# A change to a kernel

A Trainium2 kernel in Tile. Each change is traced through the code before it is run; then its result is given, and at the end why.

## The inputs

From the reference program:

~~~python
D_MODEL = 1024
BATCH = 1
SEQ = 512
DEPTH = 2
GRID_W = 64
CTX_LEN = 256
N_MIXERS = 3
EPS = 1e-6
N_HEADS = 16
N_KV_HEADS = 4
HEAD_DIM = D_MODEL // N_HEADS
Q_PER_KV = N_HEADS // N_KV_HEADS
QKV_DIM = (N_HEADS + 2 * N_KV_HEADS) * HEAD_DIM
ROPE_THETA = 10000.0
Q_BLOCK = 128
POOL_WINDOWS = (2, 4, 8, 16)
POOL_GROUP = D_MODEL // len(POOL_WINDOWS)
SSM_D_INNER = 2 * D_MODEL
SSM_HEAD_DIM = 64
SSM_HEADS = SSM_D_INNER // SSM_HEAD_DIM
SSM_GROUPS = 4
SSM_HPG = SSM_HEADS // SSM_GROUPS
SSM_STATE = 128
SSM_CONV = 4
SSM_CHUNK = 128
SSM_GN = SSM_GROUPS * SSM_STATE
SSM_CONV_DIM = SSM_D_INNER + 2 * SSM_GN
SSM_IN_DIM = SSM_D_INNER + SSM_CONV_DIM + 2 * SSM_HEADS
DT_MIN = 0.001
DT_MAX = 0.1
MOE_GROUPS = 4
MOE_EXPERTS_PER_GROUP = 8
MOE_EXPERTS = MOE_GROUPS * MOE_EXPERTS_PER_GROUP
MOE_TOPK = 2
MOE_HIDDEN = 512
MOE_BLOCK = 256
N_ATTN_LAYERS = (DEPTH + 2) // N_MIXERS
N_POOL_LAYERS = (DEPTH + 1) // N_MIXERS
N_SSM_LAYERS = DEPTH // N_MIXERS
~~~

The reference program's inputs, by name, type and shape:

~~~text
x: float32 [1, 512, 1024]
c: float32 [1, 1024]
ctx: float32 [1, 256, 1024]
c_ctx: float32 [1024]
w_ada: float32 [2, 1024, 6144]
b_ada: float32 [2, 6144]
norm_mix_g: float32 [2, 1024]
norm_ffn_g: float32 [2, 1024]
final_norm_g: float32 [1024]
attn_w_qkv: float32 [1, 1024, 1536]
attn_w_o: float32 [1, 1024, 1024]
attn_q_norm_g: float32 [1, 64]
attn_k_norm_g: float32 [1, 64]
pool_w: float32 [1, 4, 256, 256]
pool_scale: float32 [1, 1024]
ssm_w_in: float32 [0, 1024, 5184]
ssm_conv_w: float32 [0, 4, 3072]
ssm_conv_b: float32 [0, 3072]
ssm_dt_bias: float32 [0, 2, 32]
ssm_a_log: float32 [0, 2, 32]
ssm_d: float32 [0, 2, 32]
ssm_norm_g: float32 [0, 2048]
ssm_w_out: float32 [0, 2048, 1024]
moe_w_router_group: float32 [2, 1024, 4]
moe_w_router_expert: float32 [2, 1024, 32]
moe_w_gate_up: float32 [2, 32, 1024, 1024]
moe_w_down: float32 [2, 32, 512, 1024]
~~~

## The kernel

This version passes the check below. Parts that the changes do not touch are left out, as marked.

~~~python
from collections import deque
from contextlib import ExitStack
import numpy as np
import concourse.bass as bass
import concourse.tile as tile
from concourse import bacc, mybir
from concourse.bass import ds
from concourse.bass_utils import run_bass_kernel_spmd
F32 = mybir.dt.float32
F32R = mybir.dt.float32r
BF16 = mybir.dt.bfloat16
I32 = mybir.dt.int32
# ... lines 13 to 16 left out
D = 1024
KD = D // 128
SEQ = 512
NT = SEQ // 128
# ... lines 21 to 23 left out
HD = 64
# ... lines 25 to 39 left out
RING = 12
# ... lines 41 to 54 left out
def make_consts():
    c = np.zeros((128, NCONST), np.float32)
# ... lines 57 to 80 left out
class Stream:
# ... lines 82 to 86 left out
    def add(self, src, shape, key=None):
        self.todo.append((src, shape, key))
    def fill(self, limit=None):
        if limit is not None:
            self.limit = limit
        while self.todo and self.out < self.limit:
            src, shape, key = self.todo.popleft()
            t = self.pool.tile(shape, F32, tag="s8", name="wt")
            for z, part in enumerate(src if isinstance(src, list) else [src]):
                self.nc.sync.dma_start(t[:, z] if isinstance(src, list) else t, part)
            self.ready.append((key, t))
            self.out += 1
    def get(self, *key):
        while True:
# ... lines 101 to 104 left out
            self.fill(max(self.limit, self.out + 1))
    def done(self, n=1):
        self.out -= n
        self.fill()
# ... lines 109 to 112 left out
def by_two(z):
    return z.rearrange("p (q s k) -> p q k s", s=128, k=2)
def in_two(z):
    return z.rearrange("p (q k s) -> p q k s", s=128, k=2)
class Banks:
    def __init__(self, pool, bufs, names=None):
        self.pool, self.bufs, self.names = pool, bufs, names or {}
    def tile(self, shape, dt, tag=None, name=None, bufs=None):
        tag = self.names.get(tag, tag)
        return self.pool.tile(shape, dt, tag=tag, name=name, bufs=self.bufs[tag])
class Fixed:
    def __init__(self, banks):
        self.tiles = {t: [banks.tile([128, 512], F32, tag=t, name="f" + t) for _ in range(n)] for t, n in banks.bufs.items()}
        self.n = dict.fromkeys(self.tiles, 0)
    def tile(self, shape, dt, tag=None, name=None, bufs=None):
        self.n[tag] += 1
        return self.tiles[tag][self.n[tag] % len(self.tiles[tag])]
class Kernel:
    def __init__(self, tc, a, out, stop=None):
        self.tc, self.nc, self.a, self.out, self.stop = tc, tc.nc, a, out, stop
    def build(self):
        tc, nc, a = self.tc, self.nc, self.a
        with ExitStack() as es:
# ... lines 136 to 144 left out
            self.plan_stream()
            with ExitStack() as sa:
                self.attention_layer(sa)
            with ExitStack() as sm:
                self.mp = pool(sm, "moe", 1)
                self.pm = Banks(pool(sm, "psmoe", 1, space=PSUM),
                                {"g": 1, "u": 1, "t": 1, "y": 2, "ga": 1, "c": 2}, {"tr": "y", "lg": "ga"})
                self.bank = lambda tag: self.pm.tile([128, 512], F32, tag=tag, name="pb")
# ... lines 153 to 166 stand in the diff
    def load_x(self):
        self.xt = [self.big([128, 2, D], F32, "x") for _ in range(2)]
        for j in range(NT):
            self.nc.sync.dma_start(self.x(j), self.a["x"][j * 128:(j + 1) * 128])
    def x(self, j):
        return self.xt[j // 2][:, j % 2]
    def load_consts(self):
        nc, a, cp = self.nc, self.a, self.cp
# ... lines 175 to 180 left out
        self.xc = self.big([128, NC_, D], F32, "xc")
# ... lines 182 to 188 left out
        self.tri_b = cp.tile([128, 128], BF16, name="tri_b")
        self.ones_b = cp.tile([128, 128], BF16, name="ones_b")
        nc.vector.memset(self.ones_b, 1.0)
# ... lines 192 to 198 left out
    def gate_biases(self, i, queue):
        for h, m in enumerate((2, 5)):
            queue.dma_start(self.gates[64 * h:64 * h + 64].rearrange("(j c) n -> j c n", c=32)[:, 0],
                              self.a["b_ada"][i, m * D:(m + 1) * D].rearrange("(j n) -> j n", j=2))
# ... lines 203 to 205 left out
    def plan_stream(self):
        a = self.a
        st = self.st = Stream(self.nc, self.s8)
        def ada(i, b, ks=range(KD)):
            for k in ks:
                st.add(a["w_ada"][i][k * 128:(k + 1) * 128, b * 2048:(b + 1) * 2048], [128, 2048], ("ada", i, b, k))
        def qkv(n):
            for h in range(2):
                st.add(a["attn_w_qkv"][h * 512:(h + 1) * 512, n * 512:(n + 1) * 512].rearrange("(k p) n -> p k n", p=128),
# ... lines 215 to 222 left out
        def out(n, h):
            st.add(a["attn_w_o"][:, 4 * h:4 * h + 4, n * 512:(n + 1) * 512], [128, 4, 512], ("out", n, h))
# ... lines 225 to 232 left out
        def up(i, p):
            if p in ENDS:
                for k in range(KD):
                    st.add([rows2(a["moe_w_gate_up"][i, e], k // 2)[:, k % 2] for e in (2 * p, 2 * p + 1)], [128, 2, D])
                return
            for q in range(4):
                for e in (2 * p, 2 * p + 1):
                    st.add(rows2(a["moe_w_gate_up"][i, e], q), [128, 2, D])
        def down(i, p):
            if p == NPAIR - 1:
                for h in range(2):
                    for q in range(2):
                        st.add([rows2(a["moe_w_down"][i, e], q)[:, :, h * 512:(h + 1) * 512] for e in (2 * p, 2 * p + 1)],
                               [128, 2, 2, 512])
                return
            for q in range(2):
                for e in (2 * p, 2 * p + 1):
                    st.add(rows2(a["moe_w_down"][i, e], q), [128, 2, D])
# ... lines 251 to 270 left out
    def ada_part(self):
        nc = self.nc
        k, j = divmod(self.ada_k, 4)
        if j == 0:
            self.ada_w = self.st.get("ada", *self.ada_ib, k)
        nc.tensor.matmul(self.ada_ps[32 * j:32 * j + 32], self.cond[:, k], self.ada_w[:, j * 512:(j + 1) * 512],
                         start=(k == 0), stop=(k == KD - 1), tile_position=(0, 32 * j))
        if j == 3:
            self.st.done()
# ... lines 280 to 283 left out
    def ada_sums(self, i, b, other=()):
        nc = self.nc
        acc = self.big([128, 2048], F32, "acc")
        self.acc.append(acc)
        for k in range(KD):
            w = self.st.get("ada", i, b, k)
            for j in range(4):
                q = slice(j * 512, (j + 1) * 512)
                if k in other:
                    nc.scalar.activation(w[:, q] if k else acc[:, q], w[:, q], AF.Copy, scale=self.cond[:, k, 0:1])
# ... lines 294 to 299 left out
                if j == 3:
                    self.st.done()
                yield
    def ada_sums2(self, i, b):
        nc = self.nc
        acc = self.big([128, 2048], F32, "acc")
        self.acc.append(acc)
        for k in range(KD):
            w = self.st.get("ada", i, b, k)
            u, v = slice(0, ADA_CUT), slice(ADA_CUT, 2048)
            if k:
                nc.vector.scalar_tensor_tensor(acc[:, u], w[:, u], self.cond[:, k, 0:1], acc[:, u], op0=ALU.mult, op1=ALU.add)
                nc.scalar.activation(w[:, v], w[:, v], AF.Copy, scale=self.cond[:, k, 0:1])
                nc.gpsimd.tensor_tensor(acc[:, v], acc[:, v], w[:, v], op=ALU.add)
            else:
                nc.vector.tensor_scalar(acc[:, u], w[:, u], self.cond[:, k, 0:1], None, op0=ALU.mult)
                nc.scalar.activation(acc[:, v], w[:, v], AF.Copy, scale=self.cond[:, k, 0:1])
            self.st.done()
# ... lines 318 to 328 left out
    def ada_some(self, n):
        for _ in range(n):
            k = next(self.ada, None)
            if k is None:
# ... lines 333 to 343 left out
    def ada_place(self, i, b, rows, tag="tr", no_dve=False):
        nc = self.nc
        eng = nc.gpsimd if no_dve else nc.vector
        if b:
            q = slice(64 * (b - 1), 64 * b)
# ... lines 349 to 389 left out
    def rstd_of(self, ss, n, d, name, fill=None):
# ... lines 391 to 414 left out
    def big(self, shape, dt, name):
        return self.s8.tile(shape, dt, tag="s8", name=name)
    def split(self, w, hi, lo, eng=None):
        self.nc.scalar.activation(hi, w, AF.Copy)
        (eng or self.nc.vector).tensor_tensor(lo, w, hi.bitcast(F32), op=ALU.subtract)
# ... lines 420 to 451 left out
    def project(self, s1):
        nc, a, st, pool, sm, ps, ps3 = self.nc, self.a, self.st, self.pool, self.sm, self.ps, self.ps3
# ... lines 454 to 468 left out
        st.limit = 3
# ... lines 470 to 484 left out
        def scale(js, n, eng, r):
# ... lines 486 to 490 left out
        js = (4, 5)
# ... lines 492 to 509 left out
        def h_make(cond, k):
            tg = f"q{k % 3 + 1}"
            h32 = tp.tile([128, 512], F32, tag=tg, bufs=2, name="h32")
            if cond == 0:
# ... lines 514 to 516 left out
                hi, lo = (hT[z, k // 4][:, k % 4] for z in range(2))
            else:
                hi, lo = (hT[z, 2][:, k:k + 2].rearrange("p k t -> p (k t)") for z in range(2))
# ... lines 520 to 530 left out
        js = range(NT)
# ... lines 532 to 535 left out
        for part in range(2):
# ... lines 537 to 580 left out
        def parted(ch, j, q3, q2, eng=nc.vector):
            if q2 is not None:
                q = q3 if eng is nc.vector else rest[:, 128:128 + 8 * HD].rearrange("p (h d) -> p h d", d=HD)
                eng.tensor_tensor(q, q3, q2, op=ALU.add)
                q3 = q
            hl = ap.tile([128, 8, 2, HD], F32R, name="hl")
            if eng is nc.gpsimd:
                eng.tensor_copy(hl[:, :, 0], q3)
                eng.tensor_tensor(hl[:, :, 1], q3, hl[:, :, 0].bitcast(F32), op=ALU.subtract)
            elif ch < 2:
                self.split(q3, hl[:, :, 0], hl[:, :, 1])
            else:
                self.split(q3[:, :, None, :].to_broadcast([128, NKV, 2, HD]), hl[:, :NKV], hl[:, NKV:])
            return ch, j, hl
# ... lines 595 to 610 left out
        later = []
# ... lines 612 to 628 left out
        def others(n, work):
            def meanwhile():
                if n - 2 in P2:
                    P3[n - 2] = parted(*P2.pop(n - 2))
# ... lines 633 to 661 left out
        N = len(seq)
# ... lines 663 to 665 left out
        hl = parted(*P2.pop(N - 1), nc.gpsimd)
        self.last = lambda: (place(*hl), placed())
        nc.scalar.activation(sm.tile([128, 1], F32, name="warm", bufs=1), self.ones[:, 0:1], AF.Exp)
        self.ada_some(ADA_FIRST)
    def attend(self):
        nc, st, sm, ps, ps3 = self.nc, self.st, self.sm, self.ps, self.ps3
# ... lines 672 to 674 left out
        def scores(n):
            kp, qt, gp, kvl = steps[n]
            P[n] = self.pp.tile([128, 2, NKEY], F32, name="P")
            for g in range(2):
                s = S[n, g] = ps3.tile([128, 1024], F32, tag="S", name="S")
                for n0, n1 in ((0, 512), (512, NKEY)):
                    for part in range(2):
                        nc.tensor.matmul(s[:, n0:n1], self.qT[kp][kvl][:, 2 * gp + g, qt * 128:(qt + 1) * 128],
                                         self.kT[2 * kp + part][:, kvl, n0:n1], start=(part == 0), stop=(part == 1))
# ... lines 684 to 692 left out
        def turn(n, c2):
            if c2 == 0:
                pT[n] = self.big([128, NK, 256], F32, "pT")
# ... lines 696 to 701 left out
        def values(n, cs):
# ... lines 703 to 710 left out
            if gp == 1 and cs[-1] == NK - 1:
                over.append(n // 4)
        def divided(q):
            kp, qt = divmod(q, NT)
            hl = self.ohl[kp, qt // 2][:, :, :, qt % 2 * 128:(qt % 2 + 1) * 128]
            t = R.pop(q)
            nc.vector.tensor_tensor(t[:, 0], o.pop(q), t[:, 1], op=ALU.mult)
            self.split(t[:, 0].rearrange("p (g t) -> p g t", g=4), hl[:, 0], hl[:, 1], nc.gpsimd)
        def inverse(q):
            s = total.pop(q)
            nc.vector.reciprocal(s, s)
            t = self.ap.tile([128, 2, 512], F32, tag="hl", name="on") if q < 7 else self.pp.tile([128, 2, NKEY], F32, name="P")[:, :, :512]
            nc.gpsimd.tensor_copy(t[:, 0].rearrange("p (g e d) -> p g e d", g=4, e=2), s[:, :, :, None].to_broadcast([128, 4, 2, HD]))
# ... lines 724 to 731 left out
        def half_square(j):
            o = self.ap.tile([128, 2, 512], F32, tag="hl", name="ot")
            nc.scalar.activation(o[:, 0], self.x(j)[:, :512], AF.Square, accum_out=self.ssh[0][:, j:j + 1])
        N = len(steps)
        sums = self.ada_sums2(0, 2), self.ada_sums2(1, 0), self.ada_sums(1, 1, (1,))
        out = {}
        for n in range(N + 3):
            if n < N:
                if n % 8 == 0:
                    self.ohl[n // 16, n // 8 % 2] = self.big([128, 2, 4, SEQ // 2], F32R, "ohl")
# ... lines 742 to 744 left out
            if 0 < n <= N:
                d = [turn(n - 1, c2) for c2 in range(2)]
                nc.scalar.activation(*d[0], AF.Copy)
# ... lines 748 to 769 left out
            if N - 9 < n < N:
                st.limit = 2
# ... lines 772 to 798 left out
        st.fill(8)
# ... lines 800 to 802 left out
    def norm_attended(self):
        nc, st, sm, mp, pm, w2 = self.nc, self.st, self.sm, self.mp, self.pm, self.w2
        self.norm_begin()
        self.route_begin()
        r, t = [], {}
        n = 0
        def turn(j, h):
# ... lines 810 to 813 left out
            t[j, h] = mp.tile([128, 512], F32, tag="scat" if n % 3 else "aT", name="xT", bufs=2 if n % 3 else 1)
            n += 1
            nc.scalar.copy(t[j, h], p)
        def add(j, p):
            sl = slice(512, 1024)
            u = mp.tile([128, 512], F32, name="act")
            nc.vector.tensor_mul(u, p, self.gw[:, 0, sl])
            nc.vector.tensor_tensor(self.x(j)[:, sl], self.x(j)[:, sl], u, op=ALU.add)
            u = mp.tile([128, 512], F32, name="act")
            nc.scalar.activation(u, self.x(j)[:, sl], AF.Square, accum_out=self.ssh[1][:, j:j + 1])
        def norm(j, fill=None):
            ss = sm.tile([128, 1], F32, name="ss1")
# ... lines 826 to 844 stand in the diff
            p = pm.tile([128, 512], F32, tag="gu"[j % 2], name="po")
            cut = 4 if j == 1 else 3
            product(j, range(cut), p)
            if j:
                turn(j - 1, 1)
                for h in range(2):
                    self.logits(j - 1, h, t.pop((j - 1, h)))
            turn(j, 0)
            if j:
                hl[j - 1] = self.norm_high(j - 1, r[j - 1])
                self.add_shift(j - 1, r[j - 1])
            if j > 1:
                self.choose(slice(0, 2) if j == 2 else slice(2, 3))
            product(j, range(cut, KD), p)
            add(j, p)
            if j == 1:
                st.fill(10)
            if j < NT - 1:
                norm(j, (lambda: low(j - 1, 0)) if j else None)
                if j:
                    low(j - 1, 1)
            for _ in range(ADA_LAST[3 + j]):
                next(self.sums)
        st.fill(12)
        self.fw = self.gw
        self.row_spread(1, self.fw[:, 0])
        self.rank(range(3))
        self.logits(3, 0, t.pop((3, 0)))
        zeros(4, "c")
        zeros(6, "c")
        turn(3, 1)
        for z in range(2):
            self.one_hot_tile(OH, 0, z)
        norm(3, lambda: low(2, 0))
        gather(4, range(2))
        self.logits(3, 1, t.pop((3, 1)))
        hl[3] = self.norm_high(3, r[3])
        low(2, 1)
        self.one_hot_tile(OH, 0, 2)
        self.add_shift(3, r[3])
        self.choose(slice(3, 4))
        zeros(0, "g")
        zeros(2, "u")
        for k in (6, 0, 2):
            gather(k, range(2))
        for k in (4, 6, 0, 2):
            gather(k, range(2, 3))
        low(3, 0)
        self.rank(range(3, 4))
        self.one_hot_tile(OH, 0, 3)
        self.fullest_of()
        place = self.ada_total(1, 1, True)
        low(3, 1)
        self.spread_two()
        xe = self.big([128, KD, 256], F32, "xe")
        for k in range(0, KD, 2):
            gather(k, range(3, 4), (0,))
# ... lines 902 to 908 stand in the diff
            place()
            yield
        return xe, later()
    def bank(self, tag):
        return self.ps3.tile([128, 512], F32, tag=tag, name="pb")
    def prepare_out(self):
        self.gw = self.big([128, 2, D], F32, "gw")
        self.row_spread(0, self.gw[:, 0])
        self.nc.sync.dma_start(self.gw[:, 1, :NWR], self.a["w_router"][0])
    def row_spread(self, n, to):
        self.nc.sync.dma_start(to, bass.AP(tensor=self.row.tensor, offset=self.row.offset + n * D, ap=[[0, 128], [1, D]]))
# ... lines 920 to 925 left out
    def out_add(self, n, j, p):
        nc = self.nc
        sl = slice(n * 512, (n + 1) * 512)
        t = self.ap.tile([128, 2, 512], F32, tag="hl", name="ot")[:, 0]
        nc.vector.tensor_mul(t, p, self.gw[:, 0, sl])
        nc.vector.tensor_tensor(self.x(j)[:, sl], self.x(j)[:, sl], t, op=ALU.add)
    def router(self, i, dst):
# ... lines 933 to 936 left out
        for k in range(KD):
            nc.tensor.matmul(p[:, :128], B[:, k:k + 1].to_broadcast([128, 128]), self.wr(k), start=(k == 0), stop=(k == KD - 1))
# ... lines 939 to 949 left out
        nc.vector.tensor_tensor(w, w, A[:, :, None].to_broadcast([128, KD, NG + NE]), op=ALU.mult)
    def norm_begin(self):
        self.parts = [[], []]
        self.L = self.sm.tile([128, NT, NG + NE], F32, name="L", bufs=1)
        self.lg = self.bank("lg")
    def norm_high(self, j, r):
        if j % 2 == 0:
            for z in range(2):
                self.parts[z].append(self.big([128, 2, D], F32R, "xnp"))
        hi, lo = (self.parts[z][j // 2][:, j % 2] for z in range(2))
        self.nc.scalar.activation(in_two(hi), by_two(self.x(j)), AF.Copy, scale=r)
        return hi, lo
# ... lines 962 to 976 stand in the diff
            nc.tensor.matmul(self.lg[:, j * 128:(j + 1) * 128], t[:, k * 128:(k + 1) * 128], self.wr(4 * h + k), start=(h + k == 0),
                             stop=(h == 1 and k == 3))
    def add_shift(self, j, r):
        self.nc.vector.scalar_tensor_tensor(self.L[:, j], self.lg[:, j * 128:j * 128 + NG + NE], r, self.bw, op0=ALU.mult,
                                            op1=ALU.add)
    def route_begin(self):
        mp = self.mp
        t = lambda shape, name, dt=F32: mp.tile([128] + shape, dt, name="r_" + name)
        self.m4 = t([NT], "m4")
        self.og, self.both, self.le = t([NT, NG], "og"), t([NT, EPG, NG], "both"), t([NT, EPG], "le")
        self.best = t([NT], "best")
        self.top = [t([NT], f"v{c}") for c in range(2)]
        self.oh8 = [t([NT, EPG], f"oh8{c}") for c in range(2)]
        self.two, self.M = t([NT, EPG], "two"), t([NT, NE], "M", BF16)
        self.oh = [t([NT, NE], f"oh{c}") for c in range(2)]
        self.rk = t([NT, NE], "rk")
        self.fullest = t([1], "fullest", I32)
        self.pr = self.pm.tile([128, 512], F32, tag="t", name="pr")
    def choose(self, js):
        v = self.nc.vector
        n = js.stop - js.start
        b = lambda z, m: z.unsqueeze(len(z.shape)).to_broadcast(list(z.shape) + [m])
        L, og, both, le = self.L[:, js], self.og[:, js], self.both[:, js], self.le[:, js]
        def first(oh, src, best, order, m):
            if n != 2:
                for j in range(n):
                    v.scalar_tensor_tensor(oh[:, j], src[:, j], best[:, j:j + 1], order, op0=ALU.is_ge, op1=ALU.mult)
            else:
                v.tensor_tensor(oh, src, b(best, m), op=ALU.is_ge)
                v.tensor_tensor(oh, oh, order[:, None, :].to_broadcast([128, n, m]), op=ALU.mult)
            s = self.best[:, js]
            v.tensor_reduce(s, oh, axis=AX, op=ALU.max)
            v.tensor_tensor(oh, oh, b(s, m), op=ALU.is_equal)
        G = L[:, :, 0:NG]
        v.tensor_reduce(self.m4[:, js], G, axis=AX, op=ALU.max)
        first(og, G, self.m4[:, js], self.w4, NG)
        v.tensor_tensor(both.rearrange("p j e g -> p j g e"), L[:, :, NG:].rearrange("p j (g e) -> p j g e", g=NG), b(og, EPG),
                        op=ALU.mult)
        v.tensor_reduce(le, both, axis=AX, op=ALU.add)
        for c in range(2):
            top, oh8 = self.top[c][:, js], self.oh8[c][:, js]
            v.tensor_reduce(top, le, axis=AX, op=ALU.max)
            first(oh8, le, top, self.w8, EPG)
            if c == 0:
                v.scalar_tensor_tensor(le, oh8, -BIG, le, op0=ALU.mult, op1=ALU.add)
        two = self.two[:, js]
        v.tensor_add(two, self.oh8[0][:, js], self.oh8[1][:, js])
        self.spread(self.M, two, js)
    def spread(self, to, of, js):
        n = js.stop - js.start
        self.nc.vector.tensor_tensor(to[:, js].rearrange("p j (g e) -> p j g e", g=NG),
                                     of[:, :, None, :].to_broadcast([128, n, NG, EPG]),
                                     self.og[:, js].unsqueeze(3).to_broadcast([128, n, NG, EPG]), op=ALU.mult)
    def rank(self, js):
        nc, pr = self.nc, self.pr
        for j in js:
            for z in range(j + 1):
                nc.tensor.matmul(pr[:, j * NE:(j + 1) * NE], self.tri_b if z == j else self.ones_b, self.M[:, z],
                                 start=(z == 0), stop=(z == j))
        q = slice(js.start, js.stop)
        flat = lambda z: z.rearrange("p a b -> p (a b)")
        nc.vector.scalar_tensor_tensor(flat(self.rk[:, q]), pr[:, js.start * NE:js.stop * NE], 1.0, flat(self.M[:, q]), op0=ALU.add,
                                       op1=ALU.mult)
    def fullest_of(self):
        nc, pr = self.nc, self.pr
        for z in range(NT):
            nc.tensor.matmul(pr[:, NT * NE:(NT + 1) * NE], self.ones_b, self.M[:, z], start=(z == 0), stop=(z == NT - 1))
        nc.vector.tensor_reduce(self.fullest, pr[:, NT * NE:(NT + 1) * NE], axis=AX, op=ALU.max)
# ... lines 1045 to 1056 stand in the diff
        G, top = self.L[:, :, 0:NG], self.top
        pg = t([NT, NG], "pg")
        v.tensor_tensor(pg, G, self.m4[:, :, None].to_broadcast([128, NT, NG]), op=ALU.subtract)
        nc.scalar.activation(pg, pg, AF.Exp)
        gate = t([NT], "gate")
        v.tensor_reduce(gate, pg, axis=AX, op=ALU.add)
        v.reciprocal(gate, gate)
        e2 = t([NT], "e2")
# ... lines 1065 to 1074 left out
        v.tensor_tensor(whl[:, 1], w, whl[:, 0].bitcast(F32), op=ALU.subtract)
        return whl
    def slots(self):
        nc, mp, pm, v = self.nc, self.mp, self.pm, self.nc.vector
        t = lambda shape, name, dt=F32: mp.tile([128] + shape, dt, name="r_" + name)
        b = lambda z, n: z.unsqueeze(len(z.shape)).to_broadcast(list(z.shape) + [n])
        oh, rk, whl = self.oh, self.rk, self.shares()
        yield
        pw = pm.tile([128, 512], F32, tag="c", name="pw")
        tmp = t([NT, NE], "tmp")
        for c in range(2):
# ... lines 1086 to 1088 left out
            ro = mp.tile([128, NT, 128], F32R, tag="scat", name="ro", bufs=2)
            rhs = t([NT, 3, NE], "rhs", F32R)
            v.tensor_tensor(ro.rearrange("p j (e s) -> p j e s", e=2), self.iota[:, None, None, :CAP].to_broadcast([128, NT, 2, CAP]),
                            rc[:, :, None, None].to_broadcast([128, NT, 2, CAP]), op=ALU.is_equal)
# ... lines 1093 to 1101 left out
        for e in range(2):
            q = slice(64 * e, 64 * e + 64)
            v.tensor_copy(self.sinv[q], sl[q, 0, e::2])
            v.tensor_tensor(self.sw[q], sl[q, 1, e::2], sl[q, 2, e::2], op=ALU.add)
    def gather(self, i, k, OH, n, xe):
        nc, pm = self.nc, self.pm
        p = pm.tile([128, 512], F32, tag="t" if k % 2 else "ga", name="pga")
        z = 0
        for j in range(NT):
            for part in range(2):
                nc.tensor.matmul(p[:, :n], self.parts[part][j // 2][:, j % 2, k * 128:(k + 1) * 128], OH[:, j], start=(z == 0),
# ... lines 1113 to 1118 stand in the diff
        if k % 2:
            nc.vector.tensor_scalar(xe, p, A[:, k:k + 1], B[:, k:k + 1], op0=ALU.mult, op1=ALU.add)
        else:
            nc.scalar.activation(xe, p, AF.Identity, bias=B[:, k:k + 1], scale=A[:, k:k + 1])
    def up(self, xe, off, weights, after=lambda k: None):
        nc, mp, pm = self.nc, self.mp, self.pm
        pg = pm.tile([128, 512], F32, tag="g", name="pgate")
        pu = pm.tile([128, 512], F32, tag="u", name="pup")
        for k in range(KD):
            w = weights(k)
            for h, p in enumerate((pg, pu)):
                for e in range(2):
                    nc.tensor.matmul(p[64 * e:64 * e + 64], xe(k)[:, off + 64 * e:off + 64 * e + 64],
                                     w[e][:, h * 512:(h + 1) * 512], start=(k == 0), stop=(k == KD - 1), tile_position=(0, 64 * e))
            after(k)
        act = mp.tile([128, 512], F32, name="act")
        nc.scalar.activation(in_two(act), by_two(pg), AF.Silu)
        nc.vector.tensor_tensor(in_two(act), in_two(act), by_two(pu), op=ALU.mult)
        return act
    def turn_act(self, act):
        nc, mp, pm = self.nc, self.mp, self.pm
        pt = pm.tile([128, 512], F32, tag="g", name="paT")
        for j in range(4):
            nc.tensor.transpose(pt[:, j * 128:(j + 1) * 128], act[:, j * 128:(j + 1) * 128], self.ident)
        aT = mp.tile([128, 4, 128], F32, name="aT")
        nc.scalar.activation(aT.rearrange("p a b -> p (a b)"), pt, AF.Copy)
        return aT
    def down(self, aT, weights, w, gf, after=lambda k: None):
        nc, mp, pm = self.nc, self.mp, self.pm
        py = [pm.tile([128, 512], F32, tag="y", name="py") for _ in range(2)]
# ... lines 1149 to 1155 left out
        y = self.big([128, 2, D], F32R, "y")
# ... lines 1157 to 1159 left out
        for h in range(2):
            nc.vector.tensor_tensor(y[h][:, 1], py[h], y[h][:, 0].bitcast(F32), op=ALU.subtract)
        return y
    def gated(self, py, w, gf, h, y):
        nc = self.nc
        nc.vector.scalar_tensor_tensor(py, py, w, gf[:, h * 512:(h + 1) * 512], op0=ALU.mult, op1=ALU.mult)
        nc.scalar.activation(y[:, 0], py, AF.Copy)
    def scatter(self, inv):
        P = self.mp.tile([128, SEQ], F32R, name="scat", bufs=2)
        self.nc.vector.tensor_scalar(P, self.iota, inv, None, op0=ALU.is_equal)
        return P
    def combine(self, P, y, h, tags=("c",)):
        nc, pm = self.nc, self.pm
        def unit(j):
            p = pm.tile([128, 512], F32, tag=tags[j % len(tags)], name="pc")
            for part in range(2):
                nc.tensor.matmul(p, P[:, j * 128:(j + 1) * 128], y[:, part], start=(part == 0), stop=(part == 1))
# ... lines 1177 to 1179 left out
    def last_down(self, aT, w, gf, inv, after):
        nc, mp, pm, st = self.nc, self.mp, self.pm, self.st
        ss = [self.sm.tile([128, NT], F32, name=f"sq{h}") for h in range(2)]
        P = self.scatter(inv)
        py = [pm.tile([128, 512], F32, tag="y", name="py") for _ in range(2)]
        y = [self.big([128, 2, 512], F32R, "y") for _ in range(2)]
        def products(h, q):
            wd = st.get()
# ... lines 1188 to 1191 left out
            st.done()
        def parted(h):
            self.gated(py[h], w, gf, h, y[h])
            nc.vector.tensor_tensor(y[h][:, 1], py[h], y[h][:, 0].bitcast(F32), op=ALU.subtract)
        def added(h, then=None):
            ps = [pm.tile([128, 512], F32, tag=t, name="pc") for t in ("c", "g", "c", "u")]
            for part in range(2):
                for j in range(NT):
                    nc.tensor.matmul(ps[j], P[:, j * 128:(j + 1) * 128], y[h][:, part], start=(part == 0), stop=(part == 1))
            for j in range(NT):
                xs = self.x(j)[:, h * 512:(h + 1) * 512]
                nc.vector.tensor_add(xs, xs, ps[j])
                nc.scalar.activation(mp.tile([128, 512], F32, name="act"), xs, AF.Square, accum_out=ss[h][:, j:j + 1])
                if then:
                    then(j)
        products(0, 0)
        products(0, 1)
        parted(0)
# ... lines 1210 to 1213 left out
        parted(1)
        nc.vector.tensor_scalar(ss[0], ss[0], 1.0 / D, EPS, op0=ALU.mult, op1=ALU.add)
        r = [self.sm.tile([128, 2], F32, name=f"nr{z}") for z in range(2)]
        steps = [self.rstd_steps(r[z], ss[1][:, 2 * z:2 * z + 2], ss[0][:, 2 * z:2 * z + 2], f"n{z}") for z in range(2)]
        def then(j):
            if j == 2:
                next(steps[0])
        added(1, then)
        def norms():
# ... lines 1223 to 1229 left out
        return norms()
    def overflow(self, i, gf):
        nc, tc, mp, a = self.nc, self.tc, self.mp, self.a
        rko = mp.tile([128, NT, NE], F32, name="r_tmp")
        banks, self.pm = self.pm, Fixed(self.pm)
        pm = self.pm
        wts = self.big([128, 2, D], F32, "wo")
        nc.vector.tensor_copy(rko, self.rk)
        n = nc.values_load(self.fullest[0:1, 0:1], min_val=0, max_val=SEQ, skip_runtime_bounds_check_because="a count of tokens")
        with tc.For_i(CAP, n, CAP):
            nc.vector.tensor_scalar(rko, rko, -float(CAP), None, op0=ALU.add)
            whl = self.shares()
            with tc.For_i(0, NPAIR, 1) as p:
                rp = mp.tile([128, NT, 2], F32, name="rp")
                nc.vector.tensor_copy(rp, rko[:, :, ds(2 * p, 2)])
                wp = mp.tile([128, NT, 8], F32R, name="wp")
                tw = mp.tile([128, 2, NT, 2], F32, name="tw")
                for z in range(2):
                    for c in range(2):
                        nc.vector.tensor_tensor(tw[:, c], self.oh[c][:, :, ds(2 * p, 2)],
                                                whl[:, z, c].bitcast(F32)[:, :, None].to_broadcast([128, NT, 2]), op=ALU.mult)
                    nc.vector.tensor_tensor(wp[:, :, 2 * z:2 * z + 2], tw[:, 0], tw[:, 1], op=ALU.add)
                nc.vector.tensor_copy(wp[:, :, 4:8], self.tcol[:, :, None].to_broadcast([128, NT, 4]))
                OH = mp.tile([128, NT, 128], F32R, tag="scat", name="OHo", bufs=2)
                for j in range(NT):
                    nc.vector.tensor_tensor(OH[:, j].rearrange("p (e s) -> p e s", e=2),
                                            self.iota[:, None, 0:CAP].to_broadcast([128, 2, CAP]),
                                            rp[:, j, :, None].to_broadcast([128, 2, CAP]), op=ALU.is_equal)
                pw = pm.tile([128, 512], F32, tag="t", name="pwo")
                for j in range(NT):
                    nc.tensor.matmul(pw[:, 0:8], OH[:, j], wp[:, j], start=(j == 0), stop=(j == NT - 1))
                s = mp.tile([128, 8], F32, name="so")
                nc.vector.tensor_copy(s, pw[:, 0:8])
                w = mp.tile([128, 1], F32, name="wo")
                for e in range(2):
                    q = slice(64 * e, 64 * e + 64)
                    nc.vector.tensor_tensor(w[q], s[q, e:e + 1], s[q, 2 + e:3 + e], op=ALU.add)
                xe = self.fw[:, 1].rearrange("p (k n) -> p k n", k=KD)
                for k in range(KD):
                    self.gather(i, k, OH, 128, xe[:, k])
                def load(name, k):
                    q = slice(k // 2 * 256, (k // 2 + 1) * 256)
                    nc.sync.dma_start(wts, a[name][i, ds(2 * p, 2), q].rearrange("e (p k) n -> p e k n", k=2)[:, :, k % 2])
                    return wts[:, 0], wts[:, 1]
                act = self.up(lambda k: xe[:, k], 0, lambda k: load("moe_w_gate_up", k))
# ... lines 1275 to 1277 left out
                    for unit in self.combine(P, y[h], h):
                        unit()
        self.pm = banks
    def one_hot_tile(self, OH, g, j):
        self.nc.vector.tensor_tensor(OH[:, j].rearrange("p (e s) -> p e s", e=4),
                                     self.iota[:, None, 0:CAP].to_broadcast([128, 4, CAP]),
                                     self.rk[:, j, 4 * g:4 * g + 4, None].to_broadcast([128, 4, CAP]), op=ALU.is_equal)
    def one_hot(self, g):
        OH = self.mp.tile([128, NT, 256], F32R, name="OH")
# ... lines 1287 to 1296 stand in the diff
            self.gather(i, k, OH[g], 256, xe[g][:, k])
        self.overflow(i, gf)
        early = self.slots()
        st.fill(RING + 2)
        hold, comb = {}, []
        def up_weights(p, k):
            if p in ENDS:
                t = st.get()
                return t[:, 0], t[:, 1]
            if k % 2 == 0:
                hold[0] = [st.get(), st.get()]
            return hold[0][0][:, k % 2], hold[0][1][:, k % 2]
        def down_weights(k):
            if k % 2 == 0:
                hold[0] = [st.get(), st.get()]
            return hold[0][0][:, k % 2], hold[0][1][:, k % 2]
        def used(p, k):
            if p == 0:
                next(early, None)
                if k in (4, 6):
                    next(later, None)
            if p in ENDS:
# ... lines 1319 to 1326 stand in the diff
            if p % 2 == 0 and p + 2 < NPAIR:
                OH[g + 1] = self.one_hot(g + 1)
            act = self.up(lambda k: xe[g][:, k], p % 2 * 128, lambda k: up_weights(p, k), after=lambda k: used(p, k))
            for _ in early:
                pass
            turns = [lambda k=k: gather(g + 1, k) for k in range(p % 2 * 4, p % 2 * 4 + 4)] if g + 1 < NPAIR // 2 else []
            for n in range(3):
                for unit in comb[2 * n:2 * n + 2]:
# ... lines 1335 to 1343 left out
            if p in (NPAIR - 3, NPAIR - 2):
                next(late, None)
            w, inv = self.sw[:, p:p + 1], self.sinv[:, p:p + 1]
            if p == NPAIR - 1:
                nc.scalar.activation(self.sm.tile([128, 1], F32, name="warm", bufs=1), self.rk[:, 0, 0:1], AF.Sqrt)
                return self.last_down(aT, w, gf, inv, then)
            y = self.down(aT, down_weights, w, gf, lambda k: k % 2 and st.done(2))
            P = self.scatter(inv)
            comb = [unit for h in range(2) for unit in self.combine(P, y[h], h)]
    def prepare_pool(self):
        nc, a = self.nc, self.a
        gw = self.gw = self.big([128, 2, D], F32, "gw")
        pw = self.pw = self.big([128, 8, 256], F32, "pw")
        nc.sync.dma_start(gw[:, 1, :NWR], a["w_router"][1])
        self.row_load("pool_scale", lambda h: gw[32 * h:32 * h + 1, 0, :512])
        nc.sync.dma_start(pw, a["pool_w"].rearrange("g (k p) n -> p (g k) n", p=128))
        yield
        for h in range(2):
            row = self.gates[32 * h:32 * h + 1]
            nc.gpsimd.tensor_tensor(row, row, gw[32 * h:32 * h + 1, 0, :512], op=ALU.mult)
        self.row_bcast(self.bank, 2, gw[:, 0])
        for g in range(4):
            nc.gpsimd.tensor_tensor(pw[:, 2 * g:2 * g + 2], pw[:, 2 * g:2 * g + 2],
                                    gw[:, 0, None, g * 256:(g + 1) * 256].to_broadcast([128, 2, 256]), op=ALU.mult)
    def scaled(self, norms, outs):
        nc = self.nc
        engs = nc.vector, None, nc.vector, nc.gpsimd
        for j, r in norms:
            if engs[j] is None:
                nc.scalar.activation(outs[j], self.x(j), AF.Copy, scale=r)
            else:
                engs[j].tensor_scalar(outs[j], self.x(j), r, 0.0, op0=ALU.mult, op1=ALU.add)
    def pool_layer(self, norms):
        nc, mp, pm, st, sm, pw = self.nc, self.mp, self.pm, self.st, self.sm, self.pw
        xn = [self.big([128, 2, D], F32, "xn") for _ in range(2)]
        xnj = [xn[j // 2][:, j % 2] for j in range(NT)]
        self.ada_begin(pm, 1, 2, "ga")
# ... lines 1381 to 1384 left out
        self.scaled(norms, xnj)
        PAD = 16
        A, B = self.AB[1, 1, 0], self.AB[1, 0, 0]
        def turned(k):
            ab = self.big([128, 3, SEQ + 2 * PAD], F32, "pab")
# ... lines 1390 to 1392 left out
            p = pm.tile([128, 512], F32, tag=("y", "c")[k // 2 % 2], name="pt")
            for j in range(NT):
                nc.tensor.transpose(p[:, j * 128:(j + 1) * 128], xnj[j][:, k * 128:(k + 1) * 128], self.ident)
            nc.scalar.activation(h[:, PAD:PAD + SEQ], p, AF.Identity, bias=B[:, k:k + 1], scale=A[:, k:k + 1])
            return ab
        cur, diff = {}, {}
        def sums(k, ab, eng):
# ... lines 1400 to 1402 left out
            w, lo, hi = 2, 1, SEQ + 2 * PAD
            while w < WINDOWS[g]:
                o = w // 2
                eng.tensor_tensor(other[:, lo + o:hi - o], c[:, lo:hi - 2 * o], c[:, lo + 2 * o:hi], op=ALU.add)
                c, other, w, lo, hi = other, c, 2 * w, lo + o, hi - o
# ... lines 1408 to 1410 left out
        def less(k, ab):
            q = slice(PAD, PAD + SEQ)
            c, diff[k] = cur.pop(k)
            nc.vector.scalar_tensor_tensor(diff[k][:, q], c[:, q], 1.0 / WINDOWS[k // 2], ab[:, 0, q], op0=ALU.mult,
                                           op1=ALU.subtract)
        def project(g):
            ps = []
            for jj in range(2):
                p = pm.tile([128, 2, 256], F32, tag=(("g", "u"), ("y", "t"))[g % 2][jj], name="pp")
# ... lines 1420 to 1423 left out
                ps.append(p)
            return g, ps
        ss = sm.tile([128, NT, 4], F32, name="ss16")
        def added(g, ps):
            q = slice(g * 256, (g + 1) * 256)
            for jj in range(2):
                xs = self.xt[jj][:, :, q]
                nc.vector.tensor_add(xs, xs, ps[jj])
                for j in (2 * jj, 2 * jj + 1):
                    junk = mp.tile([128, 256], F32, name="act")
                    nc.scalar.activation(junk, self.x(j)[:, q], AF.Square, accum_out=ss[:, j, g:g + 1])
        xT = []
        def turn(k, tag, eng):
            if not xT:
                xT.extend(self.big([128, 4, 512], F32, "xT") for _ in range(2))
            p = pm.tile([128, 512], F32, tag=tag, name="pb")
            for j in range(NT):
                nc.tensor.transpose(p[:, j * 128:(j + 1) * 128], self.x(j)[:, k * 128:(k + 1) * 128], self.ident)
            (nc.scalar.copy if eng is nc.scalar else nc.vector.tensor_copy)(xT[k // 4][:, k % 4], p)
# ... lines 1443 to 1483 left out
        self.router(1, self.gw[:, 1])
        self.norm_begin()
        nc.tensor.matmul(self.lg, self.tri_b[:, 0:1].to_broadcast([128, 128]), self.ones_b[:, 0:1].to_broadcast([128, 512]), start=True, stop=False)
        turn(6, "y", nc.vector)
        turn(7, "c", nc.scalar)
        turn(4, "y", nc.vector)
        turn(5, "c", nc.scalar)
        logits(0, 1, 6, 7)
# ... lines 1492 to 1513 stand in the diff
    def prepare_final(self):
        self.gn = self.big([128, D], F32, "gn")
        self.row_load("final_norm_g", lambda h: self.gates[32 * h:32 * h + 1])
        yield
        self.row_bcast(self.bank, 2, self.gn)
    def gained(self):
        self.xg = [self.big([128, 512], F32, "xg") for _ in range(NT)]
        for j in range(NT):
            self.nc.gpsimd.tensor_tensor(self.xg[j], self.x(j)[:, :512], self.gn[:, :512], op=ALU.mult)
    def final(self, norms):
        nc = self.nc
        for j, r in norms:
            o = [self.big([128, 512], F32, "o") for _ in range(2)]
            nc.scalar.activation(o[0], self.xg[j], AF.Copy, scale=r)
            nc.vector.scalar_tensor_tensor(o[1], self.x(j)[:, 512:], r, self.gn[:, 512:], op0=ALU.mult, op1=ALU.mult)
            for h in range(2):
                nc.sync.dma_start(self.out[j * 128:(j + 1) * 128, h * 512:(h + 1) * 512], o[h])
def lay_out(inputs):
# ... lines 1532 to 1537 left out
    wo = f("attn_w_o")[0].reshape(2, 2, QPK, HD, D).transpose(1, 3, 0, 2, 4)
    a["attn_w_o"] = np.ascontiguousarray(wo.reshape(128, KD, D))
    wr = np.zeros((2, 128, NWR), np.float32)
# ... lines 1541 to 1547 left out
def program(a, stop=None):
    nc = bacc.Bacc("TRN2", target_bir_lowering=False, num_devices=1)
    aps = {n: nc.dram_tensor(f"in_{n}_dram", v.shape, mybir.dt.from_np(v.dtype), kind="ExternalInput").ap() for n, v in a.items()}
    out = nc.dram_tensor("out_0_dram", (SEQ, D), F32, kind="ExternalOutput").ap()
# ... lines 1552 to 1554 left out
def kernel(**inputs):
# ... lines 1556 to 1558 left out
    return r.results[0]["out_0_dram"].reshape(1, SEQ, D)
~~~

## The check

Each version is built for the chip and then run in the instruction-level simulator with its race detector on. The run must end, and the outputs must be finite and agree with the reference within bounds. A version can fail by a data race, a semaphore race, a deadlock, NaN or inf, wrong values, a read of memory that it has not written, or a refusal by the build. The simulator fills memory that was never written with NaN and refuses most reads of bytes that still belong to an earlier tile. Tile gives a tile its slot at its first write; tiles of one tag take their slots in the order in which the code first writes them, while other ready work may be reordered; a deadlock over slots is found when the kernel is built.

## Change 1, to the kernel above

~~~diff
--- before.py
+++ after.py
@@ -153,14 +153,13 @@
                 xe, later = self.norm_attended()
                 if self.stop == "attn":
                     return self.dump_x()
-                norms = self.moe(0, self.prepare_pool(), first=xe, later=later)
+                norms = self.moe(0, self.prepare_pool(), xe, later=later)
                 if self.stop == "moe0":
                     return self.dump_x()
-                self.pool_layer(norms)
+                xe = self.pool_layer(norms)
                 if self.stop == "pool":
                     return self.dump_x()
-                self.route()
-                self.final(self.moe(1, self.prepare_final(), self.gained))
+                self.final(self.moe(1, self.prepare_final(), xe, self.gained))
     def dump_x(self):
         for j in range(NT):
             self.nc.sync.dma_start(self.out[j * 128:(j + 1) * 128], self.x(j))
@@ -826,19 +825,10 @@
             nc.vector.tensor_add(ss, self.ssh[0][:, j:j + 1], self.ssh[1][:, j:j + 1])
             r.append(self.rstd_of(ss, 1, D, f"n1{j}", fill))
         OH = mp.tile([128, NT, 256], F32R, name="OH")
-        banks, hl = {}, {}
+        self.banks, hl = {}, {}
         low = lambda j, k: self.norm_low(j, r[j], *hl[j], k)
-        def zeros(k, tag):
-            banks[k] = pm.tile([128, 512], F32, tag=tag, name="pga")
-            nc.tensor.matmul(banks[k], self.tri_b[:, 0:1].to_broadcast([128, 128]), self.ones_b[:, 0:1].to_broadcast([128, 512]),
-                             start=True, stop=False)
-        def gather(k, js, parts=range(2)):
-            for z in range(2):
-                for j in js:
-                    for part in parts:
-                        nc.tensor.matmul(banks[k][:, z * 256:(z + 1) * 256],
-                                         self.parts[part][j // 2][:, j % 2, (k + z) * 128:(k + z + 1) * 128], OH[:, j], start=False,
-                                         stop=(z == 1 and j == NT - 1 and part == 1))
+        zeros = self.zeros
+        gather = lambda k, js, parts=range(2): self.gather_part(OH, k, js, parts)
         def product(j, ks, p):
             self.matmul3(p, lambda z, k: self.ohl[k // 4, j // 2][:, z, k % 4, j % 2 * 128:(j % 2 + 1) * 128], w2, ks)
         for j in range(NT):
@@ -902,7 +892,7 @@
         for k in range(0, KD, 2):
             gather(k, range(3, 4), (1,))
             for z in range(2):
-                self.modulated(0, k + z, banks[k][:, z * 256:(z + 1) * 256], xe[:, k + z])
+                self.modulated(0, k + z, self.banks[k][:, z * 256:(z + 1) * 256], xe[:, k + z])
         def later():
             self.gate_biases(1, nc.scalar)
             yield
@@ -962,15 +952,6 @@
     def norm_low(self, j, r, hi, lo, k):
         self.nc.vector.scalar_tensor_tensor(in_two(lo)[:, :, k], by_two(self.x(j))[:, :, k], r, in_two(hi.bitcast(F32))[:, :, k],
                                             op0=ALU.mult, op1=ALU.subtract)
-    def split_norm(self, j, r, y=None):
-        nc = self.nc
-        hi, lo = self.norm_high(j, r)
-        if y is None:
-            for k in range(2):
-                self.norm_low(j, r, hi, lo, k)
-        else:
-            nc.scalar.activation(in_two(y), by_two(self.x(j)), AF.Copy, scale=r)
-            nc.gpsimd.tensor_tensor(lo, y, hi.bitcast(F32), op=ALU.subtract)
     def logits(self, j, h, t):
         nc = self.nc
         for k in range(4):
@@ -1045,12 +1026,6 @@
     def spread_two(self):
         for c in range(2):
             self.spread(self.oh[c], self.oh8[c], slice(0, NT))
-    def route(self):
-        self.route_begin()
-        self.choose(slice(0, NT))
-        self.rank(range(NT))
-        self.fullest_of()
-        self.spread_two()
     def shares(self):
         nc, mp, v = self.nc, self.mp, self.nc.vector
         t = lambda shape, name, dt=F32: mp.tile([128] + shape, dt, name="r_" + name)
@@ -1113,6 +1088,17 @@
                                  stop=(z == 2 * NT - 1))
                 z += 1
         self.modulated(i, k, p[:, :n], xe)
+    def zeros(self, k, tag):
+        p = self.banks[k] = self.pm.tile([128, 512], F32, tag=tag, name="pga")
+        self.nc.tensor.matmul(p, self.tri_b[:, 0:1].to_broadcast([128, 128]), self.ones_b[:, 0:1].to_broadcast([128, 512]), start=True,
+                              stop=False)
+    def gather_part(self, OH, k, js, parts=range(2)):
+        for z in range(2):
+            for j in js:
+                for part in parts:
+                    self.nc.tensor.matmul(self.banks[k][:, z * 256:(z + 1) * 256],
+                                          self.parts[part][j // 2][:, j % 2, (k + z) * 128:(k + z + 1) * 128], OH[:, j], start=False,
+                                          stop=(z == 1 and j == NT - 1 and part == 1))
     def modulated(self, i, k, p, xe):
         nc = self.nc
         A, B = self.AB2[i][:, :KD], self.AB2[i][:, KD:]
@@ -1287,10 +1273,10 @@
         for j in range(NT):
             self.one_hot_tile(OH, g, j)
         return OH
-    def moe(self, i, late, then=lambda: None, first=None, later=iter(())):
+    def moe(self, i, late, first, then=lambda: None, later=iter(())):
         nc, st = self.nc, self.st
         gf = self.fw[:, 0]
-        xe, OH = ({0: first}, {}) if first is not None else ({}, {0: self.one_hot(0)})
+        xe, OH = {0: first}, {}
         def gather(g, k):
             if k == 0:
                 xe[g] = self.big([128, KD, 256], F32, "xe")
@@ -1319,8 +1305,6 @@
                 st.done()
             elif k % 2:
                 st.done(2)
-        for k in range(KD if first is None else 0):
-            gather(0, k)
         st.limit -= 2
         for p in range(NPAIR):
             g = p // 2
@@ -1492,22 +1476,51 @@
         st4 = sm.tile([128, NT], F32, name="ss4")
         nc.vector.tensor_reduce(st4, ss, axis=AX, op=ALU.add)
         r = self.rstd_of(st4, NT, D, "n4")
-        y = []
-        def parted(j):
-            if j % 2 == 0:
-                y.append(self.big([128, 2, D], F32, "y"))
-            self.split_norm(j, r[:, j:j + 1], y[j // 2][:, j % 2])
-        parted(0)
+        hl = {}
+        def high(j):
+            hl[j] = self.norm_high(j, r[:, j:j + 1])
+        def low(j, k):
+            self.norm_low(j, r[:, j:j + 1], *hl[j], k)
+        high(0)
         turn(2, "y", nc.vector)
         turn(3, "c", nc.scalar)
+        low(0, 0)
         logits(4, 5, 2, 3)
+        high(1)
+        low(0, 1)
+        low(1, 0)
+        self.route_begin()
         for j in range(NT):
             self.add_shift(j, r[:, j:j + 1])
-        st.fill(RING + 1)
-        for j in range(1, NT):
-            parted(j)
+        st.fill(RING)
+        self.choose(slice(0, NT))
         self.fw = self.gw
         self.row_bcast(self.bank, 5, self.fw[:, 0], nc.scalar)
+        for j in (2, 3):
+            high(j)
+        self.banks = {}
+        for k, tag in ((0, "g"), (2, "u"), (4, "c"), (6, "c")):
+            self.zeros(k, tag)
+        low(1, 1)
+        self.rank(range(NT))
+        OH = mp.tile([128, NT, 256], F32R, name="OH")
+        for j in range(2):
+            self.one_hot_tile(OH, 0, j)
+        self.fullest_of()
+        for j in range(2, NT):
+            self.one_hot_tile(OH, 0, j)
+            for k in range(2):
+                low(j, k)
+        self.spread_two()
+        xe = self.big([128, KD, 256], F32, "xe")
+        for js in (range(2), range(2, 3)):
+            for k in range(0, KD, 2):
+                self.gather_part(OH, k, js)
+        for k in range(0, KD, 2):
+            self.gather_part(OH, k, range(3, 4))
+            for z in range(2):
+                self.modulated(1, k + z, self.banks[k][:, z * 256:(z + 1) * 256], xe[:, k + z])
+        return xe
     def row_load(self, name, rows):
         for h in range(2):
             self.nc.sync.dma_start(rows(h), self.a[name].rearrange("(h n) -> h n", h=2)[h:h + 1])
~~~

### Trace

1. Hunks in diff order.
   - Call sites: `moe(0, ..., xe, later=later)`, `xe = self.pool_layer(norms)` and `moe(1, ..., xe, self.gained)`. The `route()` call goes.
   - `norm_attended`: the local `banks`, `zeros` and `gather` become `self.banks`, `self.zeros` and a lambda over `self.gather_part`. `modulated` reads `self.banks[k]`.
   - `split_norm` and `route` are deleted. `zeros` and `gather_part` become methods.
   - `moe`: new argument order. The first one-hot and first gather are gone.
   - `pool_layer` tail: two `y` tiles (tag s8) are gone and `st.fill(RING)` replaces `RING + 1`. Routing moves in, four PSUM banks (g, u, c, c) are opened with `zeros`, and OH and xe are allocated there. `xe` is returned.

2. Arguments. The signature is `moe(self, i, late, first, then=..., later=...)`. Layer 0 binds `first=xe` and `later=later`; layer 1 binds `first=xe` and `then=self.gained`. `xe, OH = {0: first}, {}` gives `xe[0]`, which `up` reads for g=0. `OH[0]` would be read only by `gather(0, k)`. The printed calls are `gather(g + 1, k)` with `OH[g + 1] = self.one_hot(g + 1)` made at even p, so the missing `OH[0]` is never looked up.

3. Layer 0 refactor. `zeros(4, "c")` now uses `self.pm`, the same object as the local `pm`. The body, flags and loop nest of `gather_part` equal those removed. The lambda passes `OH` and `parts` by position, and the later calls `gather(k, range(3, 4), (0,))` fit it. Layer 0 issues the same instructions.

4. PSUM banks in the pool tail. Supply: g 1, u 1, t 1, y 2, ga 1, c 2, which is 8 banks. `lg` sits in ga and `pr` in t. `zeros` takes g for k=0, u for k=2, and both c banks for k=4 and 6. Does anything else need g, u or c while these are open?
   - `project` tiles on g and u are read by `added` earlier.
   - `turn(3, "c")` is evacuated by ACT and its `p` has no later reader.
   - `row_bcast(self.bank, 5, ...)` comes before the `zeros` calls; its tags are in left-out lines, but whatever it takes is written and read ahead of them.
   - Between `zeros` and the last `modulated`, apart from the gathers into these four banks, only `rank` and `fullest_of` write PSUM, into `pr`.

   So no tag is requested a third time while held. `pr` has its first write in `rank`, after the `project` tile on t was read.

5. Accumulation in one bank. `zeros` opens the whole 512 columns with start=True; all gathers use start=False. The PSUM page of the Trainium skill says a first_mm clears the has_written bits of the whole bank and sets those of the columns written, so both 256-column halves add onto the opener's value. Is that value zero here too? The operands are `self.tri_b[:, 0:1]` and `self.ones_b`, constants unchanged since layer 0, and the earlier pool line that opens `self.lg` uses the same pair. Orders are j=0,1, then 2, then 3, with stop at z=1, j=3, part=1, the last matmul of each bank. Each half receives 4 token tiles × 2 parts = 8 products.

6. `modulated(1, k+z, ...)` reads z=0 through ACT and z=1 through DVE, from one bank. Could these collide? The skill's PSUM page makes two engines in one bank an error, but both go through the same `pm` tile, and Tile serializes same-bank pairs of two engines within a tensor. The next bank's matmuls target another bank. `AB2[1]` was read by the old gather after this same tail, with no writer of it printed between, so its producer is still earlier.

7. The normalized parts. `norm_begin` sets `parts = [[], []]`. `high(0)` appends pair 0, `high(1)` uses its second half, `high(2)` appends pair 1, and `high(3)` uses it. The lows run as (0,0), (0,1), (1,0), (1,1), (2,0), (2,1), (3,0), (3,1): all eight halves. Each follows the `high` of its j, so `hl[j]` exists. Reads follow: `gather_part` for j=0..2 and j=3 come after the loop over low(2) and low(3). The value is x·r − hi instead of y − hi; both are the residual of x·r. Operands are SBUF tensors and a [128,1] scalar, legal on VectorE.

8. Routing order. `add_shift` for j=0..3 fills `L`, then `choose(slice(0, 4))` writes `og`, `oh8` and `M`. With n=4 it takes the per-j branch, as the deleted `route` did. `rank(range(4))` uses 0 and 4 as bounds, columns 0 to 127 of `pr`, and writes `rk`. `one_hot_tile(OH, 0, j)` follows for j=0,1 then 2,3. `fullest_of` writes columns 128 to 159 and `fullest`; `spread_two` writes `oh[c]`. `overflow` and `slots` read these in `moe`, later. `route_begin` precedes `choose`, so no name is missing. Its r_ tiles reuse single slots of layer 0, whose last printed readers (the `warm` read of `rk` included) lie in layer 0's `norm_attended` or `moe`.

9. Slots of tag s8. Can the new `xe`, now allocated after `st.fill(RING)`, lock the ring? At the first gather: x 2, gw 1, xnp 4, xe 1 and stream at most 12, together 20. The old order held x 2, gw 1, xnp 4 and stream 13, then needed xe before any layer-1 weight was consumed: 21. The stream's extra slot and the two y tiles are gone, so demand falls. xT is released after the logits, pw after `project`; those readers do not depend on later tiles. Then `st.limit -= 2` and `st.fill(RING + 2)` act as before. For pair 1 of xnp, allocated after the 12 stream tiles, the old code also allocated it after 13.

10. Tag OH. It has one buffer in `mp`; the layer-0 tile for g=3 is read by gathers inside `moe(0)`, so its release precedes the new first write. In layer 1, `one_hot(1)` writes the next tile after every g=0 gather has been issued; those gathers wait only on rk, parts and banks, none of which needs the next OH. No cycle.

11. `self.fw = self.gw` and `row_bcast` into `fw[:, 0]` now come after `choose`. The router weights lie in `gw[:, 1]`, so the logits lose nothing. `overflow` writes `fw[:, 1]` only later. Whether left-out lines still call `split_norm` or `route` cannot be seen; no printed line does.

12. Weighing. No fault was met. The riskiest new access is the set of four open accumulation banks in the pool tail, together with xe behind twelve stream tiles. The bank side closes on the tag list g, u, c, c against `pr` in t and `lg` in ga; the slot side on `st.fill(RING)`, which lowers the demand by one. The forecast is a pass, with the remaining risk in unseen lines.

Verdict before the run: it passes the check (chance of passing: 88 in 100).

### Result

The version passed the check. It also gave the right result on a Trainium2 chip.

## Why change 1 passed

A near version deadlocked:

~~~text
DeadlockException: Deadlock detected!
Tile wo_7322 (needed by I-7331, BassTileLoopBlock from kernel.py::1225) is waiting for a slot of tag 's8' of pool 's8' (bufs=22); only 21 of that tag's slots are held (by gw_6356, wt_6654, wt_6661, wt_6671, wt_6702, wt_6746, wt_6817, wt_6824, wt_6878, wt_6885, wt_6932, wt_6938, wt_7001, wt_7166, x_2988, x_2989, xe_7240, xnp_7111, xnp_7112, xnp_7200, xnp_7201), but this control-flow block can't start until as many are free as its body uses.
If the tiles on a line above must be live at the same time, raise bufs= for their tag or give some of them another tag.
  line 1570, in kernel: nc = program(a)
  line 1565, in program: with tile.TileContext(nc) as tc:
~~~

From that version to this one:

~~~diff
--- before.py
+++ after.py
@@ -1493,5 +1493,5 @@
         for j in range(NT):
             self.add_shift(j, r[:, j:j + 1])
-        st.fill(RING + 1)
+        st.fill(RING)
         self.choose(slice(0, NT))
         self.fw = self.gw
~~~

The tightest place is tag s8 when `self.overflow(i, gf)` starts. The change now allocates `xe` in `pool_layer`, ahead of that call. Before it, layer 1 allocated `xe` in `gather(0, k)`, after `overflow`.

The near version's message lists 21 holders: x 2, gw 1, xnp 4, xe 1 and wt 13, with bufs=22. One slot is free, yet the loop block "can't start until as many are free as its body uses". `wts = self.big(...)` stands before `tc.For_i`, but it is first written inside, by `load`. The body also uses `y[h]`, which `down` takes from s8 by `self.big([128, 2, D], F32R, "y")`. The `down` call itself lies in left-out lines, so two slots is the likely need.

`st.fill(RING)` holds 12 weights, so 20 slots are held and two are free: 22 in all. The single differing line, `st.fill(RING + 1)`, gives 21 and the deadlock. The rule comes from the message.

The earlier kernel could keep 13 weights because `xe` was not yet held: 2 + 1 + 4 + 13 = 20. Layer 0, with `xe` allocated early, already used `st.fill(12)`. After `overflow`, `st.fill(RING + 2)` brings the total to 2 + 1 + 4 + 1 + 14 = 22, again the limit. On chip the passing version gave the right result; the near one yields no program.

The trace in hindsight. The forecast was right. Step 9 decided it by examining `st.fill(RING)`, but it counted only to the first gather and never added `overflow`'s block.

Step 9 is false in "The old order held x 2, gw 1, xnp 4 and stream 13, then needed xe ...: 21". `overflow` and `st.fill(RING + 2)` came before the old `xe`, making 2 + 1 + 4 + 14 + 1 = 22. Its "demand falls" and step 12's "lowers the demand by one" do not hold at the place that decides: the weight slot saved is taken by `xe`, so `overflow` starts with 20 held both before and after.

Step 9's order "`st.limit -= 2` and `st.fill(RING + 2)`" is reversed in the code.

Step 10's "g=3" is false: 32 experts at four per one-hot tile (`4 * g:4 * g + 4`) make groups 0 to 7, so the last layer-0 tile is that of g=7. The step's conclusion stands.

Step 5 rested on the left-out `make_consts` for the zero opener; the correct result supports it. The pass also settles step 11's doubt about remaining callers.

To carry over. When a tile's allocation moves ahead of a Tile loop block, recount the slots of its tag held at the block's start and add all others that the block's body uses, including tiles named before the loop but first written inside it.
